# A change to a kernel

A Trainium2 kernel in Tile. Each change is traced through the code before it is run; then its result is given, and at the end why.

## The inputs

From the reference program:

~~~python
D_MODEL = 1024
BATCH = 1
SEQ = 128
DEPTH = 2
DEC_BATCH = 1
DEC_SEQ = 1024
PAST_LEN = 128
GRID_W = 64
N_EVEN = (DEPTH + 1) // 2
N_ODD = DEPTH // 2
CONV_CH = D_MODEL // 2
FOURIER_CH = D_MODEL - CONV_CH
FOURIER_GROUPS = 4
FOURIER_GROUP_CH = FOURIER_CH // FOURIER_GROUPS
SSM_GROUP_CH = 16
SSM_GROUPS = D_MODEL // SSM_GROUP_CH
SSM_STATE = 64
D_FF = ((8 * D_MODEL + 3 * 256 - 1) // (3 * 256)) * 256
N_MOD = 6
RMS_EPS = 1e-6
LAMBDA_RE_MAX = -1e-4
kernel_name = 'bidir_conv_fourier_s5_prefix_dit'
_drawn_inputs = setup_inputs
def setup_inputs(seed: int = 0) -> dict:
    key = jax.random.key(seed)
    ks = jax.random.split(key, 24)
    f32 = jnp.float32
    def nrm(k, shape, s):
        return s * jax.random.normal(k, shape, f32)
    G, P, Hg = SSM_GROUPS, SSM_STATE, SSM_GROUP_CH
    lam_shape = (N_ODD, 2, G, P)
    return {
        'x_prompt': nrm(ks[0], (BATCH, SEQ, D_MODEL), 1.0),
        'x_sample': nrm(ks[1], (DEC_BATCH, DEC_SEQ, D_MODEL), 1.0),
        'state_ssm': nrm(ks[2], (DEC_BATCH, N_ODD, 2, G, P, 2), 0.5),
        'c': nrm(ks[3], (DEC_BATCH, D_MODEL), 1.0),
        'c_ctx': nrm(ks[4], (D_MODEL,), 1.0),
        'w_ada': nrm(ks[5], (DEPTH, D_MODEL, N_MOD * D_MODEL), 0.5 * D_MODEL ** -0.5),
        'b_ada': nrm(ks[6], (DEPTH, N_MOD * D_MODEL), 0.02),
        'norm1_g': 1.0 + nrm(ks[7], (DEPTH, D_MODEL), 0.02),
        'norm2_g': 1.0 + nrm(ks[8], (DEPTH, D_MODEL), 0.02),
        'final_g': 1.0 + nrm(ks[9], (D_MODEL,), 0.02),
        'w_in_mix': nrm(ks[10], (N_EVEN, D_MODEL, 3 * CONV_CH + FOURIER_CH), D_MODEL ** -0.5),
        'w_conv': nrm(ks[11], (N_EVEN, 3, CONV_CH), 3 ** -0.5),
        'w_out_mix': nrm(ks[12], (N_EVEN, CONV_CH + FOURIER_CH, D_MODEL), (CONV_CH + FOURIER_CH) ** -0.5),
        'ssm_lambda_re': -0.5 + nrm(ks[13], lam_shape, 0.01),
        'ssm_lambda_im': math.pi * jnp.arange(P, dtype=f32) + nrm(ks[14], lam_shape, 0.01),
        'ssm_log_step': jax.random.uniform(ks[15], (N_ODD, 2, G), f32, math.log(1e-3), math.log(1e-1)),
        'ssm_b_re': nrm(ks[16], (N_ODD, 2, G, P, Hg), (2 * Hg) ** -0.5),
        'ssm_b_im': nrm(ks[17], (N_ODD, 2, G, P, Hg), (2 * Hg) ** -0.5),
        'ssm_c_re': nrm(ks[18], (N_ODD, 2, G, Hg, P), (2 * P) ** -0.5),
        'ssm_c_im': nrm(ks[19], (N_ODD, 2, G, Hg, P), (2 * P) ** -0.5),
        'ssm_d': nrm(ks[20], (N_ODD, D_MODEL), 1.0),
        'w_glu': nrm(ks[21], (N_ODD, D_MODEL, 2 * D_MODEL), D_MODEL ** -0.5),
        'w_ffn_in': nrm(ks[22], (DEPTH, D_MODEL, 2 * D_FF), D_MODEL ** -0.5),
        'w_ffn_out': nrm(ks[23], (DEPTH, D_FF, D_MODEL), D_FF ** -0.5),
    }
def setup_inputs(seed=0):
    import zlib
    import numpy as np
    out = dict(_drawn_inputs(seed))
    spreads = {}
    factors = {'norm1_g': 2.916,
     'norm2_g': 7.542,
     'final_g': 8.098,
     'ssm_lambda_re': 20.704,
     'ssm_c_re': 21.6,
     'state_ssm': 8.0,
     'ssm_c_im': 8.0}
    for name, (base, spread) in spreads.items():
        noise = np.random.default_rng([zlib.crc32(name.encode()), seed]).standard_normal(out[name].shape)
        drawn = base * np.exp(spread * noise) if base else spread * noise
        out[name] = __import__('jax').numpy.asarray(drawn.astype(out[name].dtype))
    for name, factor in factors.items():
        out[name] = (out[name] * factor).astype(out[name].dtype)
    return out
~~~

## The kernel

This version passes the check below. Parts that the changes do not touch are left out, as marked.

~~~python
import math
from contextlib import ExitStack
import numpy as np
import concourse.bass as bass
import concourse.tile as tile
from concourse import mybir
from concourse.masks import make_identity
from concourse._compat import with_exitstack
F32 = mybir.dt.float32
F32R = mybir.dt.float32r
I32 = mybir.dt.int32
AF = mybir.ActivationFunctionType
OP = mybir.AluOpType
PSUM = bass.MemoryType.PSUM
DRAM = bass.MemoryType.DRAM
D = 1024
NF = D // 128
LAT = 1024
CTX = 128
TOK = LAT + CTX
CW = 384
NCH = TOK // CW
DFF = 2816
NH = DFF // 128
GRID = 64
EPS = 1e-6
T8 = 8
NC_LAT = LAT // T8
NC_CTX = CTX // T8
UW = NC_CTX + 1 + NC_LAT
W = UW + 1
LX = NC_CTX + 1
SLOT = 8 * W
def segs(ch):
    lo, hi = ch * CW, (ch + 1) * CW
    out = []
    if lo < LAT:
        out.append((lo, min(hi, LAT), 0))
    if hi > LAT:
        out.append((max(lo, LAT), hi, 1))
    return out
# ... lines 42 to 48 left out
    y_prompt, y_sample, new_state, stop_after=None, dbg=None,
):
    nc = tc.nc
    V, S, G, PE = nc.vector, nc.scalar, nc.gpsimd, nc.tensor
    uid = [0]
    def nm(p):
        uid[0] += 1
        return f"{p}{uid[0]}"
    const = ctx.enter_context(tc.tile_pool(name="const", bufs=1))
    dram = ctx.enter_context(tc.tile_pool(name="dram", bufs=1, space=DRAM))
    psp = ctx.enter_context(tc.tile_pool(name="psp", bufs=1, space=PSUM))
    wp = ctx.enter_context(tc.tile_pool(name="wp", bufs=2))
    xp = ctx.enter_context(tc.tile_pool(name="xp", bufs=8))
    sqp = ctx.enter_context(tc.tile_pool(name="sqp", bufs=3))
    rqp = ctx.enter_context(tc.tile_pool(name="rqp", bufs=16))
    def bank(p="mm"):
        return psp.tile([128, 512], F32, tag="mm", name=nm(p), bufs=6)
    def aux(p="ax"):
        return psp.tile([128, 512], F32, tag="ax", name=nm(p), bufs=2)
    def xtile(p="x"):
        return xp.tile([128, TOK], F32, tag="x", name=nm(p))
    ident = const.tile([128, 128], F32, name="ident")
    make_identity(nc, ident)
    ones = const.tile([128, 1], F32, name="ones")
    V.memset(ones, 1.0)
    vec_a = const.tile([128, 96], F32, name="vec_a")
    vec_b = const.tile([128, 64], F32, name="vec_b")
    modt = [const.tile([128, 48, 2], F32, name=f"modt{l}") for l in range(2)]
    scale_t = [const.tile([128, 4, 8, 2], F32, name=f"scalet{l}") for l in range(2)]
    cond = const.tile([128, 8, 32], F32, name="cond")
    sel = const.tile([128, 2], F32, name="sel")
    N1, N2, FG, WC = 0, 16, 32, 40
    NVB = 52
    def load_w(src, k0, nk, c0, ncol):
        raw = wp.tile([128, 1024], F32, tag="wraw", name=nm("wraw"))
        r3 = raw[:, :nk * ncol].rearrange("p (k c) -> p k c", k=nk)
        nc.sync.dma_start(r3, src[k0 * 128:(k0 + nk) * 128, c0:c0 + ncol].rearrange("(k p) c -> p k c", p=128))
        hi = wp.tile([128, 1024], F32R, tag="whi", name=nm("whi"))
        lo = wp.tile([128, 1024], F32R, tag="wlo", name=nm("wlo"))
        n = nk * ncol
        S.activation(hi[:, :n], raw[:, :n], AF.Copy)
        V.tensor_sub(lo[:, :n], raw[:, :n], hi[:, :n].bitcast(F32))
        return (hi[:, :n].rearrange("p (k c) -> p k c", k=nk), lo[:, :n].rearrange("p (k c) -> p k c", k=nk))
    def mm3(ps, w, wk, wc, xs, start, stop):
        wh = w[0][:, wk, wc:wc + 128]
        wl = w[1][:, wk, wc:wc + 128]
        PE.matmul(ps, wh, xs[0], start=start, stop=False)
        PE.matmul(ps, wh, xs[1], start=False, stop=False)
        PE.matmul(ps, wl, xs[0], start=False, stop=stop)
    def gemm_tile(w, wc, h, ch):
        ps = bank()
        for k in range(NF):
            mm3(ps[:, :CW], w, k, wc, h[k][ch], k == 0, k == NF - 1)
        return ps[:, :CW]
    class Pools:
        def __init__(self, hp, act, tmp, nt=4, na=24, ns=0):
            self.hp, self.act, self.tmp, self.nt, self.na, self.ns = hp, act, tmp, nt, na, ns
        def a(self, p, dt=F32):
            return self.act.tile([128, CW], dt, tag="a", name=nm(p), bufs=self.na)
        def h(self, p, dt=F32):
            return self.hp.tile([128, CW], dt, tag="h", name=nm(p), bufs=48)
        def s(self, p, dt=F32):
            return self.act.tile([128, CW], dt, tag="s", name=nm(p), bufs=self.ns) if self.ns else self.a(p, dt)
        def t(self, p):
            return self.tmp.tile([128, CW], F32, tag="tmp", name=nm(p), bufs=self.nt)
        def pair(self, p, src, lo_eng=None, alloc=None):
            alloc = alloc or self.h
            hi, lo = alloc(p + "h", F32R), alloc(p + "l", F32R)
            S.activation(hi, src, AF.Copy)
            (lo_eng or V).tensor_sub(lo, src, hi.bitcast(F32))
            return hi, lo
    def rsqrt(v, n):
        i1 = rqp.tile([128, 12], I32, tag="rq", name=nm("rq"))
        i2 = rqp.tile([128, 12], I32, tag="rq", name=nm("rq"))
        a = rqp.tile([128, 12], F32, tag="rq", name=nm("rq"))
        V.tensor_scalar(i1[:, :n], v.bitcast(I32), 1, None, op0=OP.arith_shift_right)
        V.tensor_scalar(i2[:, :n], i1[:, :n], -1.0, 1597463007.0, op0=OP.mult, op1=OP.add)
        y = i2[:, :n].bitcast(F32)
        for _ in range(4):
            V.tensor_mul(a[:, :n], y, y)
            V.scalar_tensor_tensor(a[:, :n], a[:, :n], -0.5, v, op0=OP.mult, op1=OP.mult)
            V.scalar_tensor_tensor(y, a[:, :n], 1.5, y, op0=OP.add, op1=OP.mult)
        return y
    class Norm:
        def __init__(self, P):
            self.P, self.r = P, {}
            self.ssq = [sqp.tile([128, CW], F32, tag="ssq", name=nm("ssq")) for _ in range(NCH)]
        def add(self, xt, f, ch):
            lo, hi = ch * CW, (ch + 1) * CW
            if f == 0:
                S.activation(self.ssq[ch], xt[:, lo:hi], AF.Square)
            else:
                sq = self.P.t("sq")
                S.activation(sq, xt[:, lo:hi], AF.Square)
                G.tensor_add(self.ssq[ch], self.ssq[ch], sq)
            if f == NF - 1:
                self.rstd(ch)
        def rstd(self, ch):
            ps = aux("nst")
            for j in range(3):
                PE.matmul(ps[:, j:j + 1], self.ssq[ch][:, j * 128:(j + 1) * 128], ones, start=True, stop=True)
            v = rqp.tile([128, 12], F32, tag="rq", name=nm("v"))
            V.tensor_scalar(v[:, :3], ps[:, :3], 1.0 / D, EPS, op0=OP.mult, op1=OP.add)
            self.r[ch] = rsqrt(v[:, :3], 3)
        def scale(self, ch):
            return spread(self.r[ch])
    def spread(r):
        rb = aux("nrb")
        for j in range(3):
            PE.transpose(rb[:, j * 128:(j + 1) * 128], r[:, j:j + 1].to_broadcast([128, 128]), ident)
        return rb
    def modulated(P, rb, ch, xs, l, which, h):
        sc = scale_t[l]
        lo, hi = ch * CW, (ch + 1) * CW
        for f in range(NF):
            t = P.t("t")
            V.tensor_mul(t, xs[f][:, lo:hi], rb[:, :CW])
            for a, b, s in segs(ch):
                S.activation(t[:, a - lo:b - lo], t[:, a - lo:b - lo], AF.Identity,
                             scale=sc[:, which, f, s:s + 1], bias=modt[l][:, 24 * which + f, s:s + 1])
            h[f][ch] = P.pair("h", t, G if f % 2 else V)
    def newh():
        return [[None] * NCH for _ in range(NF)]
    def vectors(P):
# ... lines 173 to 192 left out
    def ada_slice(P, l, s, eng=None):
        ps = aux("ada")
# ... lines 195 to 206 left out
    def ada_load(pool, l, s):
        raw = pool.tile([128, 8, 128], F32, tag="araw", name=nm("araw"), bufs=1)
        nc.scalar.dma_start(raw, w_ada[l, :, s * 128:s * 128 + 128].rearrange("(k p) c -> p k c", p=128))
        return raw
    def ada_block(P, l, s, raw):
        ps = aux("ada")
        for k in range(8):
            j = k % 4
            PE.matmul(ps[32 * j:32 * j + 32, :128], cond[:, k, :], raw[:, k, :], start=(k < 4), stop=(k >= 4))
        row = P.t("arow")[:, :128]
        S.activation(row, ps[:, :128], AF.Copy)
        po = aux("adat")
        PE.matmul(po[:, 0:2], row, sel, start=True, stop=True)
        V.tensor_scalar(modt[l][:, s, :], po[:, 0:2], vec_a[:, 48 * l + s:48 * l + s + 1], None, op0=OP.add)
    def ada_scale(l, which):
        V.tensor_scalar(scale_t[l][:, which], modt[l][:, 24 * which + 8:24 * which + 16, :], 1.0, None, op0=OP.add)
        g0 = (N1 if which == 0 else N2) + 8 * l
        V.tensor_mul(scale_t[l][:, which], scale_t[l][:, which],
                     vec_b[:, g0:g0 + 8, None].to_broadcast([128, 8, 2]))
    def gate(l, which, f, s):
        return modt[l][:, 24 * which + 16 + f, s:s + 1]
    sgn_col = const.tile([128, 1], F32, name="sgn_col")
    nc.scalar.dma_start(sgn_col, dft_edge)
    def mixer(P, big, x, h, norm2):
        def bslot(p):
            return big.tile([128, TOK], F32, tag="b", name=nm(p))
        small = P.tmp.tile([128, 256], F32, tag="dsm", name="dsm", bufs=1)
        nc.scalar.dma_start(small, dft_small)
        z = []
        zps = P.tmp.tile([128, 512], F32, tag="zps", name="zps", bufs=1)
        zed = P.tmp.tile([128, 4, 2], F32, tag="zed", name="zed", bufs=1)
        s_l = 1.0 / math.sqrt(LAT * 128)
        def four_in(i):
            w = load_w(w_in_mix[0], 0, NF, 1536 + i * 128, 128)
            ft = bslot("f")
            for ch in range(NCH):
                S.activation(ft[:, ch * CW:(ch + 1) * CW], gemm_tile(w, 0, h, ch), AF.Copy)
            fo = bslot("ff")
            V.tensor_add(fo[:, 1:512], ft[:, 1:512], ft[:, 1023:512:-1])
            V.tensor_copy(fo[:, 0:513:512], ft[:, 0:513:512])
            V.memset(fo[:, 513:514], 0.0)
            V.tensor_sub(fo[:, 514:1025], ft[:, 1:512], ft[:, 1023:512:-1])
            return ft, fo
        def channel_dft(i, ft, fo):
            zt = [P.a("z") for _ in range(3)]
            for g in range(3):
# ... lines 253 to 304 left out
        for half in range(2):
# ... lines 306 to 309 left out
        for i in range(4):
# ... lines 311 to 329 left out
            for ch in range(NCH):
                y[4 + i][ch] = P.pair("y", yf[:, ch * CW:(ch + 1) * CW])
        for ch in range(NCH):
            for o in range(NF):
                w = load_w(w_out_mix[0], 0, NF, o * 128, 128)
                update(x, o, ch, gemm_tile(w, 0, y, ch), 0, 0)
                norm2.add(x[o], o, ch)
    def update(x, o, ch, ps, l, which):
        for a, b, s in segs(ch):
            V.scalar_tensor_tensor(x[o][:, a:b], ps[:, a - ch * CW:b - ch * CW], gate(l, which, o, s),
                                   x[o][:, a:b], op0=OP.mult, op1=OP.add)
    def ffn(P, l, x, h, norm_next, steps=None, nsteps=0, at_end=None, per_chunk=None):
        hid = {}
        done = [0.0, 0.0]
        def pump(work):
            done[0] += work
            while steps is not None and done[1] < nsteps * min(1.0, done[0] / (NH * NCH * 2 * 24 + NH * NF * NCH * 3)):
                done[1] += 1
                next(steps, None)
        def inner(j):
            wg = load_w(w_ffn_in[l], 0, NF, j * 128, 128)
            wu = load_w(w_ffn_in[l], 0, NF, DFF + j * 128, 128)
            hid[j] = []
            for ch in range(NCH):
                sg = P.t("sg")
                S.activation(sg, gemm_tile(wg, 0, h, ch), AF.Silu)
                pump(24)
                V.tensor_mul(sg, sg, gemm_tile(wu, 0, h, ch))
                hid[j].append(P.pair("hid", sg, alloc=P.a))
                pump(24)
        def outer(j0, last):
            ws = [load_w(w_ffn_out[l], j0, 2, q * 512, 512) for q in range(2)]
            order = [(o, ch) for ch in range(NCH) for o in range(NF)] if last else \
                    [(o, ch) for o in range(NF) for ch in range(NCH)]
            for o, ch in order:
                ps = bank()[:, :CW]
                for i in range(2):
                    mm3(ps, ws[o // 4], i, (o % 4) * 128, hid[j0 + i][ch], i == 0, i == 1)
                update(x, o, ch, ps, l, 1)
                if last:
                    norm_next.add(x[o], o, ch)
                    if o == 3 and ch and per_chunk:
                        per_chunk(ch - 1)
                pump(6)
            hid.pop(j0), hid.pop(j0 + 1)
        for j in range(NH):
            inner(j)
            if j >= 2 and j % 2 == 0:
                outer(j - 2, False)
        if steps is not None:
            for _ in steps:
                pass
        if at_end:
            at_end()
        outer(NH - 2, True)
    rho = const.tile([128, 64], F32, name="rho")
    e_d = dram.tile([8, 2, 128, 1024], F32, name="e_d")
    f_d = dram.tile([8, 2, 128, 1024], F32, name="f_d")
    t_d = dram.tile([8, 2, 128, 8 * W], F32, name="t_d")
    m_d = dram.tile([8, 16, T8, 8, 128], F32, name="m_d")
    u_d = dram.tile([8, 128, T8, UW], F32, name="u_d")
    yd_d = dram.tile([8, 128, T8, UW], F32, name="yd_d")
    x_d = dram.tile([8, 128, TOK], F32, name="x_d")
    def exp_poly(P, x, n):
        def t(p, dt=F32):
            return P.s(p, dt)[:, :n]
# ... lines 396 to 398 left out
        V.tensor_scalar(k, xc, 1.4426950408889634, 12582912.0, op0=OP.mult, op1=OP.add)
# ... lines 400 to 403 left out
        cs = [1.0 / math.factorial(i) for i in range(8)]
        V.tensor_scalar(p, r, cs[7], None, op0=OP.mult)
# ... lines 406 to 409 left out
        V.tensor_scalar(k, k, 127.0, 8388608.0, op0=OP.add, op1=OP.mult)
        V.tensor_copy(ki, k)
        V.scalar_tensor_tensor(p, p, 1.0, ki.bitcast(F32), op0=OP.add, op1=OP.mult)
        return p
    def sincos(P, a, n):
        def t(p):
            return P.s(p)[:, :n]
# ... lines 417 to 436 left out
        V.tensor_scalar(sn, z, c_s[8], None, op0=OP.mult)
# ... lines 438 to 441 left out
        V.scalar_tensor_tensor(sn, sn, 1.0, r, op0=OP.add, op1=OP.mult)
        V.tensor_scalar(cn, z, c_c[9], None, op0=OP.mult)
# ... lines 444 to 447 left out
        V.tensor_scalar(cn, cn, 1.0, None, op0=OP.add)
        return sn, cn
    def state_layout(dst0, dst1, dup):
        ps = aux("sl")
        PE.transpose(ps[:, :128], dup, ident)
        V.tensor_copy(dst0, ps[0:64, 0:64])
        V.tensor_copy(dst1, ps[64:128, 64:128])
    class Tables:
        def __init__(self, pool):
            def t(n, k):
                return pool.tile([128, k, 64], F32, name=n, bufs=1)
            self.pf = [t("pf0", 10), t("pf1", 10)]
            self.pe = [t("pe0", 8), t("pe1", 8)]
            self.t2 = [t("t20", 8), t("t21", 8)]
            self.w = [t("w0", 1), t("w1", 1)]
        def build(self, P, pool):
            def sm(p, k=1):
                return pool.tile([128, k, 64], F32, tag=p, name=nm(p), bufs=1)
            lam = []
            for i, src in enumerate((ssm_lambda_re, ssm_lambda_im)):
                dup = pool.tile([128, 128], F32, tag="dup", name=nm("dup"), bufs=2)
# ... lines 469 to 538 left out
            yield
    def cmul(dst, a, b, c, d, tmp, op):
        V.tensor_mul(dst, a, b)
        V.tensor_mul(tmp, c, d)
        V.tensor_tensor(dst, dst, tmp, op=op)
    def table_steps(P, pool, tb):
        dcol = pool.tile([64, 32], F32, name="dcol", bufs=1)
        idb = pool.tile([64, 16], F32, name="idb", bufs=1)
# ... lines 547 to 550 left out
        def wt(p):
            return pool.tile([128, CW], F32, tag="wt", name=nm(p), bufs=4)
        def fetch(f):
            raw, nat = [], []
            for i in range(2):
                br = pool.tile([128, 8, 16], F32, tag=f"br{i}", name=nm("br"), bufs=1)
# ... lines 557 to 566 left out
        def prepare(f, raw, nat):
# ... lines 568 to 571 left out
            for i in range(2):
                ctt = pool.tile([128, 8, 16], F32, tag=f"ct{i}", name=nm("ct"), bufs=1)
                S.activation(ctt.rearrange("p g c -> p (g c)"), ps[:, 128 * i:128 * i + 128], AF.Copy)
                ct.append(ctt)
                bb.append(pool.tile([128, 8, 16], F32, tag=f"bb{i}", name=nm("bb"), bufs=1))
# ... lines 577 to 581 left out
        def batch(f, q, ct, bb):
            g0, l0 = 8 * f + 2 * q, 2 * q
            B = [bb[i][:, l0:l0 + 2, :, None].to_broadcast([128, 2, 16, 8]) for i in range(2)]
            C = [ct[i][:, l0:l0 + 2, None, :].to_broadcast([128, 2, 10, 16]) for i in range(2)]
# ... lines 586 to 619 left out
            def level(k):
                n = min(2 ** k, W - 2 ** k)
                o = 2 ** k
                cb = [t2[i][:, :, k:k + 1].to_broadcast([128, 2, n]) for i in range(2)]
                tmp = P.s("tm")[:, :2 * n].rearrange("p (g c) -> p g c", g=2)
                cmul(tt[0][:, :, o:o + n], tt[0][:, :, 0:n], cb[0], tt[1][:, :, 0:n], cb[1], tmp, OP.subtract)
                cmul(tt[1][:, :, o:o + n], tt[1][:, :, 0:n], cb[0], tt[0][:, :, 0:n], cb[1], tmp, OP.add)
# ... lines 627 to 680 left out
    class S5In:
        def __init__(self, pool, x, norm):
            self.pool, self.x, self.norm = pool, x, norm
            self.us = [pool.tile([128, SLOT], F32, tag=tag, name=nm("u"), bufs=S5.BUFS[tag])[:, :T8 * UW]
                       .rearrange("p (t c) -> p t c", t=T8) for tag in ("D", "D", "D", "D", "re", "re", "re", "tp")]
            for f in range(NF):
                self.last = G.memset(self.us[f][:, :, NC_CTX:LX], 0.0)
        def chunk(self, ch, then=None):
            lo, hi = ch * CW, (ch + 1) * CW
            rb = self.norm.scale(ch)
            for f in range(NF):
                t = self.pool.tile([128, CW], F32, tag="t", name=nm("t"), bufs=4)
                V.tensor_mul(t, self.x[f][:, lo:hi], rb[:, :CW])
                for a, b, s in segs(ch):
                    c0 = 0 if s else LX + a // T8
                    S.activation(self.us[f][:, :, c0:c0 + (b - a) // T8],
                                 t[:, a - lo:b - lo].rearrange("p (c t) -> p t c", t=T8), AF.Identity,
                                 scale=scale_t[1][:, 0, f, s:s + 1], bias=modt[1][:, f, s:s + 1])
                if ch == NCH - 1:
                    nc.sync.dma_start(u_d[f], self.us[f])
                    if f < 2:
                        then(f)
    class S5:
        def __init__(self, P, pools, x):
            self.P, self.pools, self.x = P, pools, x
            self.fin = [P.tmp.tile([128, 64], F32, name=f"fin{i}", bufs=1) for i in range(2)]
            self.fz = [[P.tmp.tile([128, 1024], F32, name=f"fz{d}{i}", bufs=1) for i in range(2)] for d in range(2)]
            for i in range(2):
                V.memset(self.fz[0][i][64:128], 0.0)
                V.memset(self.fz[1][i][0:64], 0.0)
            self.st, self.tab, self.u, self.m, self.d0, self.zp = {}, {}, {}, {}, {}, {}
            self.smask = P.tmp.tile([128, W], F32, name="smask", bufs=1)
            G.memset(self.smask, 1.0)
            G.memset(self.smask[:, 0:1], 0.0)
            G.memset(self.smask[0:64, LX:LX + 1], 0.0)
            G.memset(self.smask[64:128, NC_LAT + 1:NC_LAT + 2], 0.0)
            self.h0 = [P.tmp.tile([128, 2, 64], F32, name=f"h0{i}", bufs=1) for i in range(2)]
            nat = P.t("nat")[:, :128].rearrange("p (s r) -> p s r", r=2)
            nc.scalar.dma_start(nat, state_ssm[0, 0].rearrange("d g p r -> (d g) p r"))
            for i in range(2):
                dup = P.t("dup")[:, :128]
                for q in range(2):
                    S.activation(dup[:, 64 * q:64 * q + 64], nat[:, :, i], AF.Copy)
                G.memset(self.h0[i], 0.0)
                state_layout(self.h0[i][0:64, 1, :], self.h0[i][64:128, 0, :], dup)
        BUFS = {"U": 3, "T": 4, "d0": 2, "D": 4, "re": 3, "tp": 1, "yz": 4}
        def t(self, tag, p):
            return self.pools[0 if tag in ("D", "re", "tp") else 1].tile([128, SLOT], F32, tag=tag, name=nm(p),
                                                                         bufs=self.BUFS[tag])
        @staticmethod
        def g3(t, w=W):
            return t[:, :8 * w].rearrange("p (g c) -> p g c", g=8)
        def load_tables(self, f):
            e, tt = [], []
            for i in range(2):
                et = wp.tile([128, 1024], F32, tag=("wraw", "whi")[i], name=nm("E"))
                nc.sync.dma_start(et, e_d[f, i])
                e.append(et)
            for i in range(2):
                ttt = self.t("T", "T")
                nc.sync.dma_start(ttt, t_d[f, i])
                tt.append(ttt)
            self.tab[f] = e, tt
        def load_in(self, f):
            u = self.t("U", "U")
            nc.sync.dma_start(self.g3(u, UW), bass.AP(tensor=u_d.tensor, offset=u_d[f].offset,
                                                      ap=[[UW, 128], [16 * T8 * UW, 8], [1, UW]]))
            self.u[f] = self.g3(u, UW)
        def load_out(self, f):
            m = wp.tile([128, 1024], F32, tag="wlo", name=nm("M"))
            nc.sync.dma_start(m, m_d[f].rearrange("c t g n -> (c t) (g n)"))
            for d in range(2):
                for i in range(2):
                    nc.sync.dma_start(self.fz[d][i][64 * d:64 * d + 64], f_d[f, i, 64 * d:64 * d + 64])
            self.m[f] = m
        def decay(self, f):
            d0 = self.t("d0", "d0")
            for g in range(8):
                S.activation(self.g3(d0)[:, g, :], self.smask, AF.Copy, scale=rho[:, 8 * f + g:8 * f + g + 1])
            self.d0[f] = d0
        def front(self, f):
            u3 = self.u[f]
            e, tt = self.tab.pop(f)
            ds = [self.t("D", "D") for _ in range(2)]
            for i in range(2):
                d3 = self.g3(ds[i])
                for b0, nb in ((0, 3), (3, 3), (6, 2)):
                    ps = bank("S")
                    for j in range(nb):
                        g = b0 + j
                        PE.matmul(ps[0:64, j * UW:(j + 1) * UW], e[i][:, g * 128:g * 128 + 64], u3[:, g, :],
                                  start=True, stop=True)
                        PE.matmul(ps[64:128, j * UW:(j + 1) * UW], e[i][:, g * 128 + 64:g * 128 + 128],
                                  u3[:, g, ::-1], start=True, stop=True)
                    S.activation(d3[:, b0:b0 + nb, 1:W], ps[:, :nb * UW].rearrange("p (g c) -> p g c", g=nb), AF.Copy)
                S.activation(d3[:, :, 0], self.h0[i][:, 0, 8 * f:8 * f + 8], AF.Copy)
                S.activation(d3[0:64, :, LX], self.h0[i][0:64, 1, 8 * f:8 * f + 8], AF.Copy)
            self.st[f] = [tt, ds]
        def rot(self, tt, a, b, op_re, op_im):
            re, tmp = self.t("re", "re"), self.t("tp", "tp")
            V.tensor_mul(re, tt[0], a)
            V.tensor_mul(tmp, tt[1], b)
            V.tensor_tensor(re, re, tmp, op=op_re)
            V.tensor_mul(b, tt[0], b)
            V.tensor_mul(a, tt[1], a)
            V.tensor_tensor(b, b, a, op=op_im)
            return re, b
        def scan(self, f):
            tt, ds = self.st[f]
            d0 = self.d0.pop(f)
            r = self.rot(tt, ds[0], ds[1], OP.add, OP.subtract)
            for i in range(2):
                V.tensor_tensor_scan(r[i], d0, r[i], 0.0, op0=OP.mult, op1=OP.add)
            z = self.rot(tt, r[0], r[1], OP.subtract, OP.add)
            self.st[f] = z
        def back(self, f):
            z, u3, m = self.st.pop(f), self.u.pop(f), self.m.pop(f)
            yt = self.t("yz", "y")
            for b0, nb in ((0, 3), (3, 3), (6, 2)):
                ps = bank("Y")
                for j in range(nb):
                    g = b0 + j
                    cs = slice(g * 128, (g + 1) * 128)
                    out = ps[:, j * UW:(j + 1) * UW]
                    PE.matmul(out, m[:, cs], u3[:, g, :], start=True, stop=False)
                    for i in range(2):
                        z3 = self.g3(z[i])
                        PE.matmul(out, self.fz[0][i][:, cs], z3[:, g, 0:UW], start=False, stop=False)
                        PE.matmul(out, self.fz[1][i][:, cs], z3[:, g, UW - 1::-1], start=False, stop=(i == 1))
                S.activation(yt[:, b0 * UW:(b0 + nb) * UW], ps[:, :nb * UW], AF.Copy)
            nc.scalar.dma_start(bass.AP(tensor=yd_d.tensor, offset=yd_d[f].offset,
                                        ap=[[UW, 128], [16 * T8 * UW, 8], [1, UW]]), self.g3(yt, UW))
            for i in range(2):
                S.activation(self.fin[i][0:64, 8 * f:8 * f + 8], self.g3(z[i])[0:64, :, NC_CTX], AF.Copy)
                S.activation(self.fin[i][64:128, 8 * f:8 * f + 8], self.g3(z[i])[64:128, :, W - 1], AF.Copy)
            zp = self.t("yz", "zp")
            nc.gpsimd.dma_start(zp[:, :8 * UW], yd_d[f].rearrange("p t n -> p (t n)"))
            self.zp[f] = zp
        def gelu(self, f):
            zt = xtile("z")
            zv = self.g3(self.zp.pop(f), UW)
            S.activation(zt[:, :LAT].rearrange("p (t c) -> p t c", t=T8), zv[:, :, LX:], AF.Gelu_apprx_tanh)
            S.activation(zt[:, LAT:].rearrange("p (t c) -> p t c", t=T8), zv[:, :, :NC_CTX], AF.Gelu_apprx_tanh)
            return zt
        def early(self):
            self.load_tables(0)
            self.load_tables(1)
            self.load_out(0)
            self.decay(0)
            self.decay(1)
        def spill(self, f):
            xs = self.t("yz", "xs")
            for a, b in ((0, LAT), (LAT, TOK)):
                G.tensor_scalar(xs[:, a:b].rearrange("p (t c) -> p t c", t=T8),
                                self.x[f][:, a:b].rearrange("p (c t) -> p t c", t=T8), 1.0, 0.0, op0=OP.mult, op1=OP.add)
            nc.gpsimd.dma_start(x_d[f], xs[:, :TOK])
        def run(self, after):
            z = []
            self.front(0)
            for f in range(NF):
                self.scan(f)
                if f + 1 < NF:
                    self.front(f + 1)
                if f + 2 < NF:
                    self.load_tables(f + 2)
                    self.load_in(f + 2)
                if f:
                    self.back(f - 1)
                    self.load_out(f)
                if f + 2 < NF:
                    self.decay(f + 2)
                if f > 1:
                    z.append(self.gelu(f - 2))
                with tc.issue_after(after.ins if hasattr(after, "ins") else after):
                    self.spill(f)
            self.back(NF - 1)
            z += [self.gelu(f) for f in (NF - 2, NF - 1)]
            return z
    def states_out(P, fin):
        st = P.t("st")[0:64, :256].rearrange("g (d p r) -> g d p r", d=2, r=2)
        for i in range(2):
            ps = aux("fin")
            PE.transpose(ps[:64, :128], fin[i], ident)
            V.tensor_copy(st[:, :, :, i], ps[:64, :128].rearrange("g (d p) -> g d p", d=2))
        nc.sync.dma_start(new_state[0, 0].rearrange("d g p r -> g d (p r)"),
                          st.rearrange("g d p r -> g d (p r)"))
    def glu(P, z, x, norm):
        for ch in range(NCH):
            for i in range(NF):
                wg = load_w(w_glu[0], 0, NF, D + i * 128, 128)
                wa = load_w(w_glu[0], 0, NF, i * 128, 128)
                sg = P.t("sg")
                S.activation(sg, gemm_tile(wg, 0, z, ch), AF.Sigmoid)
                pa = gemm_tile(wa, 0, z, ch)
                lo = ch * CW
                for a, b, s in segs(ch):
                    V.scalar_tensor_tensor(sg[:, a - lo:b - lo], pa[:, a - lo:b - lo], gate(1, 0, i, s),
                                           sg[:, a - lo:b - lo], op0=OP.mult, op1=OP.mult)
                V.tensor_add(x[i][:, lo:lo + CW], x[i][:, lo:lo + CW], sg)
                norm.add(x[i], i, ch)
    def final_out(P, op, norm, x):
        for ch in range(NCH):
            r = norm.r[ch]
            lo = ch * CW
            for half in range(2):
                pss = [bank("fo") for _ in range(3)]
                for q in range(4):
                    f = 4 * half + q
                    t = P.t("t")
                    V.tensor_scalar(t, x[f][:, lo:lo + CW], vec_b[:, FG + f:FG + f + 1], None, op0=OP.mult)
                    for j in range(3):
                        PE.transpose(pss[j][:, q * 128:(q + 1) * 128], t[:, j * 128:(j + 1) * 128], ident)
                for j in range(3):
                    o = op.tile([128, 512], F32, tag="o", name=nm("o"))
                    if j == 1:
                        V.tensor_scalar(o, pss[j], r[:, j:j + 1], None, op0=OP.mult)
                    else:
                        S.activation(o, pss[j], AF.Copy, scale=r[:, j:j + 1])
                    b = 3 * ch + j
                    cs = slice(half * 512, half * 512 + 512)
                    if b < 8:
                        nc.sync.dma_start(y_sample[0].rearrange("(c t) d -> t c d", t=T8)[b, :, cs], o)
                    else:
                        for t in range(T8):
                            nc.sync.dma_start(y_prompt[0].rearrange("(c t) d -> t c d", t=T8)[t, :, cs],
                                              o[16 * t:16 * t + 16, :])
    x = [xtile() for _ in range(NF)]
    with ExitStack() as right:
        hp = right.enter_context(tc.tile_pool(name="hp", bufs=1, side="right", reuse_waits="tile"))
        with tc.tile_pool(name="act0", bufs=1, reuse_waits="tile") as act, \
                tc.tile_pool(name="tmp0", bufs=2, reuse_waits="tile") as tmp0, tc.tile_pool(name="big0", bufs=5, reuse_waits="tile") as big0:
            P = Pools(hp, act, tmp0, 3)
            vectors(P)
            raws = []
            v9 = rqp.tile([128, 12], F32, tag="rq", name="v9")
# ... lines 916 to 924 left out
            for i in range(9):
                sq = big0.tile([128, TOK], F32, tag="b", name=nm("sq"))
# ... lines 927 to 942 left out
            ada_scale(0, 0)
            h = newh()
            for ch in range(NCH):
                modulated(P, spread(r9[:, 3 * ch:3 * ch + 3]), ch, x, 0, 0, h)
            n2 = Norm(P)
            mixer(P, big0, x, h, n2)
            if stop_after == "mixer":
                for f in range(NF):
                    nc.sync.dma_start(dbg[f], x[f])
                return
            h = newh()
            for ch in range(NCH):
                modulated(P, n2.scale(ch), ch, x, 0, 1, h)
        with tc.tile_pool(name="act1", bufs=1, reuse_waits="tile") as act, \
                tc.tile_pool(name="tmp1", bufs=2, reuse_waits="tile") as tmp1, tc.tile_pool(name="tab", bufs=1, reuse_waits="tile") as tab:
            P = Pools(hp, act, tmp1, 3, 18, 5)
            n3 = Norm(P)
            tb = Tables(tab)
            def fill():
                with tc.tile_pool(name="tb0", bufs=5, reuse_waits="tile") as tb0:
                    yield from tb.build(P, tb0)
                with tc.tile_pool(name="wk", bufs=1, reuse_waits="tile") as wk:
                    g = table_steps(P, wk, tb)
                    yield from g
                    ada_scale(1, 0)
                    ada_scale(1, 1)
                    yield
            s5 = {}
            def at_end():
                right.pop_all().close()
                s5["big"] = right.enter_context(tc.tile_pool(name="big1", bufs=1, side="right", reuse_waits="tile"))
                s5["in"] = S5In(s5["big"], x, n3)
            def per_chunk(ch):
                s5["in"].chunk(ch)
            ffn(P, 0, x, h, n3, fill(), 500, at_end, per_chunk)
            if stop_after == "ffn0":
                for f in range(NF):
                    nc.sync.dma_start(dbg[f], x[f])
                return
        with tc.tile_pool(name="big2", bufs=1, reuse_waits="tile") as big2, \
                tc.tile_pool(name="tmp2", bufs=2, reuse_waits="tile") as tmp2:
            P = Pools(None, None, tmp2)
            s5_in = s5["in"]
            s5 = S5(P, (s5["big"], big2), x)
            s5.early()
            s5_in.chunk(NCH - 1, s5.load_in)
            z = s5.run(s5_in.last)
            states_out(P, s5.fin)
    with tc.tile_pool(name="hp1", bufs=1, side="right", reuse_waits="tile") as hp, \
            tc.tile_pool(name="act2", bufs=1, reuse_waits="tile") as act, tc.tile_pool(name="tmp3", bufs=2, reuse_waits="tile") as tmp3, \
            tc.tile_pool(name="outp", bufs=6, reuse_waits="tile") as outp:
        P = Pools(hp, act, tmp3)
        zz = newh()
# ... lines 996 to 998 left out
        for f in range(NF):
            for ch in (1, 2):
                zz[f][ch] = P.pair("z", z[f][:, ch * CW:(ch + 1) * CW])
            nc.gpsimd.dma_start(x[f], x_d[f])
        n4 = Norm(P)
        glu(P, zz, x, n4)
        if stop_after == "glu":
            for f in range(NF):
                nc.sync.dma_start(dbg[f], x[f])
            return
        h = newh()
        for ch in range(NCH):
            modulated(P, n4.scale(ch), ch, x, 1, 1, h)
        n5 = Norm(P)
        ffn(P, 1, x, h, n5)
        final_out(P, outp, n5, x)
def dft_constants():
    n = np.arange(128)
    ang = 2.0 * np.pi * ((n[:, None] * n[None, :]) % 128) / 128.0
    small = np.concatenate([np.cos(ang), np.sin(ang)], axis=1).astype(np.float32)
    m = np.arange(512)
    ang = 2.0 * np.pi * ((m[:, None] * m[None, :]) % LAT) / float(LAT)
    edge = np.where(n % 2 == 0, 1.0, -1.0)[:, None]
    return {
        "dft_small": small,
        "dft_cos": np.cos(ang).astype(np.float32),
        "dft_sin": np.sin(ang).astype(np.float32),
        "dft_edge": np.ascontiguousarray(edge).astype(np.float32),
    }
_INS = ['x_prompt', 'x_sample', 'state_ssm', 'c', 'c_ctx', 'w_ada', 'b_ada', 'norm1_g', 'norm2_g', 'final_g',
        'w_in_mix', 'w_conv', 'w_out_mix', 'ssm_lambda_re', 'ssm_lambda_im', 'ssm_log_step',
        'ssm_b_re', 'ssm_b_im', 'ssm_c_re', 'ssm_c_im', 'ssm_d', 'w_glu', 'w_ffn_in', 'w_ffn_out']
_OUTS = [('y_prompt', (1, 128, 1024)), ('y_sample', (1, 1024, 1024)), ('new_state', (1, 1, 2, 64, 64, 2))]
def kernel(**inputs):
# ... lines 1033 to 1037 left out
    for name, a in data:
        arrays[f"in_{name}_dram"] = a
        args[name] = nc.dram_tensor(f"in_{name}_dram", a.shape, mybir.dt.from_np(a.dtype), kind="ExternalInput").ap()
    for name, shape in _OUTS:
        args[name] = nc.dram_tensor(f"out_{name}_dram", shape, F32, kind="ExternalOutput").ap()
# ... lines 1043 to 1047 left out
~~~

## The check

Each version is built for the chip and then run in the instruction-level simulator with its race detector on. The run must end, and the outputs must be finite and agree with the reference within bounds. A version can fail by a data race, a semaphore race, a deadlock, NaN or inf, wrong values, a read of memory that it has not written, or a refusal by the build. The simulator fills memory that was never written with NaN and refuses most reads of bytes that still belong to an earlier tile. Tile gives a tile its slot at its first write; tiles of one tag take their slots in the order in which the code first writes them, while other ready work may be reordered; a deadlock over slots is found when the kernel is built.

## Change 1, to the kernel above

~~~diff
--- before.py
+++ after.py
@@ -124,7 +124,7 @@
         V.tensor_scalar(i1[:, :n], v.bitcast(I32), 1, None, op0=OP.arith_shift_right)
         V.tensor_scalar(i2[:, :n], i1[:, :n], -1.0, 1597463007.0, op0=OP.mult, op1=OP.add)
         y = i2[:, :n].bitcast(F32)
-        for _ in range(4):
+        for _ in range(3):
             V.tensor_mul(a[:, :n], y, y)
             V.scalar_tensor_tensor(a[:, :n], a[:, :n], -0.5, v, op0=OP.mult, op1=OP.mult)
             V.scalar_tensor_tensor(y, a[:, :n], 1.5, y, op0=OP.add, op1=OP.mult)
@@ -137,16 +137,16 @@
             lo, hi = ch * CW, (ch + 1) * CW
             if f == 0:
                 S.activation(self.ssq[ch], xt[:, lo:hi], AF.Square)
-            else:
-                sq = self.P.t("sq")
-                S.activation(sq, xt[:, lo:hi], AF.Square)
+                return
+            sq = self.P.s("sq")
+            S.activation(sq, xt[:, lo:hi], AF.Square)
+            if f < NF - 1:
                 G.tensor_add(self.ssq[ch], self.ssq[ch], sq)
-            if f == NF - 1:
-                self.rstd(ch)
-        def rstd(self, ch):
+                return
             ps = aux("nst")
             for j in range(3):
-                PE.matmul(ps[:, j:j + 1], self.ssq[ch][:, j * 128:(j + 1) * 128], ones, start=True, stop=True)
+                for part in (self.ssq[ch], sq):
+                    PE.matmul(ps[:, j:j + 1], part[:, j * 128:(j + 1) * 128], ones, start=part is not sq, stop=part is sq)
             v = rqp.tile([128, 12], F32, tag="rq", name=nm("v"))
             V.tensor_scalar(v[:, :3], ps[:, :3], 1.0 / D, EPS, op0=OP.mult, op1=OP.add)
             self.r[ch] = rsqrt(v[:, :3], 3)
@@ -227,7 +227,7 @@
         return modt[l][:, 24 * which + 16 + f, s:s + 1]
     sgn_col = const.tile([128, 1], F32, name="sgn_col")
     nc.scalar.dma_start(sgn_col, dft_edge)
-    def mixer(P, big, x, h, norm2):
+    def mixer(P, big, x, h, norm2, hn):
         def bslot(p):
             return big.tile([128, TOK], F32, tag="b", name=nm(p))
         small = P.tmp.tile([128, 256], F32, tag="dsm", name="dsm", bufs=1)
@@ -334,6 +334,9 @@
                 w = load_w(w_out_mix[0], 0, NF, o * 128, 128)
                 update(x, o, ch, gemm_tile(w, 0, y, ch), 0, 0)
                 norm2.add(x[o], o, ch)
+                if ch and o == 1:
+                    modulated(P, norm2.scale(ch - 1), ch - 1, x, 0, 1, hn)
+        modulated(P, norm2.scale(NCH - 1), NCH - 1, x, 0, 1, hn)
     def update(x, o, ch, ps, l, which):
         for a, b, s in segs(ch):
             V.scalar_tensor_tensor(x[o][:, a:b], ps[:, a - ch * CW:b - ch * CW], gate(l, which, o, s),
@@ -701,19 +704,25 @@
                     if f < 2:
                         then(f)
     class S5:
-        def __init__(self, P, pools, x):
-            self.P, self.pools, self.x = P, pools, x
-            self.fin = [P.tmp.tile([128, 64], F32, name=f"fin{i}", bufs=1) for i in range(2)]
-            self.fz = [[P.tmp.tile([128, 1024], F32, name=f"fz{d}{i}", bufs=1) for i in range(2)] for d in range(2)]
-            for i in range(2):
-                V.memset(self.fz[0][i][64:128], 0.0)
-                V.memset(self.fz[1][i][0:64], 0.0)
+        def __init__(self, pool, x):
+            self.pools, self.x = [pool], x
             self.st, self.tab, self.u, self.m, self.d0, self.zp = {}, {}, {}, {}, {}, {}
-            self.smask = P.tmp.tile([128, W], F32, name="smask", bufs=1)
+            self.smask = pool.tile([128, W], F32, name="smask", bufs=1)
             G.memset(self.smask, 1.0)
             G.memset(self.smask[:, 0:1], 0.0)
             G.memset(self.smask[0:64, LX:LX + 1], 0.0)
             G.memset(self.smask[64:128, NC_LAT + 1:NC_LAT + 2], 0.0)
+            for f in range(2):
+                self.load_tables(f)
+                self.decay(f)
+        def begin(self, P, pool):
+            self.P = P
+            self.pools.append(pool)
+            self.fin = [P.tmp.tile([128, 64], F32, name=f"fin{i}", bufs=1) for i in range(2)]
+            self.fz = [[P.tmp.tile([128, 1024], F32, name=f"fz{d}{i}", bufs=1) for i in range(2)] for d in range(2)]
+            for i in range(2):
+                S.activation(self.fz[0][i][64:128], ones[64:128].to_broadcast([64, 1024]), AF.Copy, scale=0.0)
+                S.activation(self.fz[1][i][0:64], ones[0:64].to_broadcast([64, 1024]), AF.Copy, scale=0.0)
             self.h0 = [P.tmp.tile([128, 2, 64], F32, name=f"h0{i}", bufs=1) for i in range(2)]
             nat = P.t("nat")[:, :128].rearrange("p (s r) -> p s r", r=2)
             nc.scalar.dma_start(nat, state_ssm[0, 0].rearrange("d g p r -> (d g) p r"))
@@ -723,9 +732,10 @@
                     S.activation(dup[:, 64 * q:64 * q + 64], nat[:, :, i], AF.Copy)
                 G.memset(self.h0[i], 0.0)
                 state_layout(self.h0[i][0:64, 1, :], self.h0[i][64:128, 0, :], dup)
+            self.load_out(0)
         BUFS = {"U": 3, "T": 4, "d0": 2, "D": 4, "re": 3, "tp": 1, "yz": 4}
         def t(self, tag, p):
-            return self.pools[0 if tag in ("D", "re", "tp") else 1].tile([128, SLOT], F32, tag=tag, name=nm(p),
+            return self.pools[tag in ("U", "yz")].tile([128, SLOT], F32, tag=tag, name=nm(p),
                                                                          bufs=self.BUFS[tag])
         @staticmethod
         def g3(t, w=W):
@@ -822,12 +832,6 @@
             S.activation(zt[:, :LAT].rearrange("p (t c) -> p t c", t=T8), zv[:, :, LX:], AF.Gelu_apprx_tanh)
             S.activation(zt[:, LAT:].rearrange("p (t c) -> p t c", t=T8), zv[:, :, :NC_CTX], AF.Gelu_apprx_tanh)
             return zt
-        def early(self):
-            self.load_tables(0)
-            self.load_tables(1)
-            self.load_out(0)
-            self.decay(0)
-            self.decay(1)
         def spill(self, f):
             xs = self.t("yz", "xs")
             for a, b in ((0, LAT), (LAT, TOK)):
@@ -864,7 +868,7 @@
             V.tensor_copy(st[:, :, :, i], ps[:64, :128].rearrange("g (d p) -> g d p", d=2))
         nc.sync.dma_start(new_state[0, 0].rearrange("d g p r -> g d (p r)"),
                           st.rearrange("g d p r -> g d (p r)"))
-    def glu(P, z, x, norm):
+    def glu(P, z, x, norm, hn):
         for ch in range(NCH):
             for i in range(NF):
                 wg = load_w(w_glu[0], 0, NF, D + i * 128, 128)
@@ -878,32 +882,34 @@
                                            sg[:, a - lo:b - lo], op0=OP.mult, op1=OP.mult)
                 V.tensor_add(x[i][:, lo:lo + CW], x[i][:, lo:lo + CW], sg)
                 norm.add(x[i], i, ch)
-    def final_out(P, op, norm, x):
-        for ch in range(NCH):
-            r = norm.r[ch]
-            lo = ch * CW
-            for half in range(2):
-                pss = [bank("fo") for _ in range(3)]
-                for q in range(4):
-                    f = 4 * half + q
-                    t = P.t("t")
-                    V.tensor_scalar(t, x[f][:, lo:lo + CW], vec_b[:, FG + f:FG + f + 1], None, op0=OP.mult)
-                    for j in range(3):
-                        PE.transpose(pss[j][:, q * 128:(q + 1) * 128], t[:, j * 128:(j + 1) * 128], ident)
+                if ch and i == 1:
+                    modulated(P, norm.scale(ch - 1), ch - 1, x, 1, 1, hn)
+        modulated(P, norm.scale(NCH - 1), NCH - 1, x, 1, 1, hn)
+    def final_out(P, op, norm, x, ch):
+        r = norm.r[ch]
+        lo = ch * CW
+        for half in range(2):
+            pss = [bank("fo") for _ in range(3)]
+            for q in range(4):
+                f = 4 * half + q
+                t = P.t("t")
+                V.tensor_scalar(t, x[f][:, lo:lo + CW], vec_b[:, FG + f:FG + f + 1], None, op0=OP.mult)
                 for j in range(3):
-                    o = op.tile([128, 512], F32, tag="o", name=nm("o"))
-                    if j == 1:
-                        V.tensor_scalar(o, pss[j], r[:, j:j + 1], None, op0=OP.mult)
-                    else:
-                        S.activation(o, pss[j], AF.Copy, scale=r[:, j:j + 1])
-                    b = 3 * ch + j
-                    cs = slice(half * 512, half * 512 + 512)
-                    if b < 8:
-                        nc.sync.dma_start(y_sample[0].rearrange("(c t) d -> t c d", t=T8)[b, :, cs], o)
-                    else:
-                        for t in range(T8):
-                            nc.sync.dma_start(y_prompt[0].rearrange("(c t) d -> t c d", t=T8)[t, :, cs],
-                                              o[16 * t:16 * t + 16, :])
+                    PE.transpose(pss[j][:, q * 128:(q + 1) * 128], t[:, j * 128:(j + 1) * 128], ident)
+            for j in range(3):
+                o = op.tile([128, 512], F32, tag="o", name=nm("o"))
+                if j == 1:
+                    V.tensor_scalar(o, pss[j], r[:, j:j + 1], None, op0=OP.mult)
+                else:
+                    S.activation(o, pss[j], AF.Copy, scale=r[:, j:j + 1])
+                b = 3 * ch + j
+                cs = slice(half * 512, half * 512 + 512)
+                if b < 8:
+                    nc.sync.dma_start(y_sample[0].rearrange("(c t) d -> t c d", t=T8)[b, :, cs], o)
+                else:
+                    for t in range(T8):
+                        nc.sync.dma_start(y_prompt[0].rearrange("(c t) d -> t c d", t=T8)[t, :, cs],
+                                          o[16 * t:16 * t + 16, :])
     x = [xtile() for _ in range(NF)]
     with ExitStack() as right:
         hp = right.enter_context(tc.tile_pool(name="hp", bufs=1, side="right", reuse_waits="tile"))
@@ -945,14 +951,13 @@
             for ch in range(NCH):
                 modulated(P, spread(r9[:, 3 * ch:3 * ch + 3]), ch, x, 0, 0, h)
             n2 = Norm(P)
-            mixer(P, big0, x, h, n2)
+            hn = newh()
+            mixer(P, big0, x, h, n2, hn)
+            h = hn
             if stop_after == "mixer":
                 for f in range(NF):
                     nc.sync.dma_start(dbg[f], x[f])
                 return
-            h = newh()
-            for ch in range(NCH):
-                modulated(P, n2.scale(ch), ch, x, 0, 1, h)
         with tc.tile_pool(name="act1", bufs=1, reuse_waits="tile") as act, \
                 tc.tile_pool(name="tmp1", bufs=2, reuse_waits="tile") as tmp1, tc.tile_pool(name="tab", bufs=1, reuse_waits="tile") as tab:
             P = Pools(hp, act, tmp1, 3, 18, 5)
@@ -971,6 +976,7 @@
             def at_end():
                 right.pop_all().close()
                 s5["big"] = right.enter_context(tc.tile_pool(name="big1", bufs=1, side="right", reuse_waits="tile"))
+                s5["run"] = S5(s5["big"], x)
                 s5["in"] = S5In(s5["big"], x, n3)
             def per_chunk(ch):
                 s5["in"].chunk(ch)
@@ -982,9 +988,8 @@
         with tc.tile_pool(name="big2", bufs=1, reuse_waits="tile") as big2, \
                 tc.tile_pool(name="tmp2", bufs=2, reuse_waits="tile") as tmp2:
             P = Pools(None, None, tmp2)
-            s5_in = s5["in"]
-            s5 = S5(P, (s5["big"], big2), x)
-            s5.early()
+            s5, s5_in = s5["run"], s5["in"]
+            s5.begin(P, big2)
             s5_in.chunk(NCH - 1, s5.load_in)
             z = s5.run(s5_in.last)
             states_out(P, s5.fin)
@@ -1001,17 +1006,15 @@
                 zz[f][ch] = P.pair("z", z[f][:, ch * CW:(ch + 1) * CW])
             nc.gpsimd.dma_start(x[f], x_d[f])
         n4 = Norm(P)
-        glu(P, zz, x, n4)
+        h = newh()
+        glu(P, zz, x, n4, h)
         if stop_after == "glu":
             for f in range(NF):
                 nc.sync.dma_start(dbg[f], x[f])
             return
-        h = newh()
-        for ch in range(NCH):
-            modulated(P, n4.scale(ch), ch, x, 1, 1, h)
         n5 = Norm(P)
-        ffn(P, 1, x, h, n5)
-        final_out(P, outp, n5, x)
+        ffn(P, 1, x, h, n5, per_chunk=lambda ch: final_out(P, outp, n5, x, ch))
+        final_out(P, outp, n5, x, NCH - 1)
 def dft_constants():
     n = np.arange(128)
     ang = 2.0 * np.pi * ((n[:, None] * n[None, :]) % 128) / 128.0
~~~

### Trace

1. Hunks in order.
- `rsqrt`: Newton trips go from 4 to 3; tag `rq`.
- `Norm.add`: `sq` comes from `P.s` (tag `s`, or `a` when `ns` is 0). At f = 7 two matmuls per column go into an `ax` bank, in place of the GpSimd add.
- `mixer`: takes `hn`; `modulated` runs for chunk ch−1 at o = 1 and for chunk 2 at the end; tags `h`, `tmp`, `ax`.
- `S5.__init__`: `smask` moves to the passed pool; `load_tables(0..1)` (tags `wraw`, `whi`, `T`) and `decay(0..1)` (tag `d0`) move here.
- `begin`: `fin`, `fz`, `h0`, `load_out(0)`; the `fz` halves are zeroed on ScalarE.
- `S5.t`: `U` and `yz` go to `pools[1]`; the rest, now with `T` and `d0`, go to `pools[0]`.
- `early` is removed.
- `glu`: `modulated` is interleaved as in `mixer`; `final_out` takes one chunk.
- Driver: `S5(...)` is built in `at_end`; `begin` follows `ffn`; `final_out` becomes `per_chunk` of the second `ffn`.

2. `rsqrt`. Do three trips suffice? The bit-trick seed is off by about 3.4e-2. The fp32 rounding of an integer near 1.6e9 adds about 128/2^23 = 1.5e-5. Each trip gives e → 1.5e²: 1.7e-3, then 4.6e-6, then 3e-11. The last figure is under fp32 rounding.

3. `Norm.add`, accumulation. For j = 0: `ssq` with `start=True`, then `sq` with `start=False, stop=True`, both onto `ps[:, 0:1]`. Then j = 1 and j = 2 do the same. Can the start at j = 1 spoil column 0? The Trainium skill, page "PSUM — Partial Sum Buffer", states that a first matmul clears the written-bits of the bank and not the data, and that matmuls complete in program order. Group 0 is finished before group 1 starts. `ssq` holds f = 0..6 and `sq` holds f = 7, so all eight squares are summed. The removed `G.tensor_add` carried the dependence on the last square; the PE now reads `sq` itself.

4. `Norm.add`, slots of `sq`. In the first `ffn`, `Pools(hp, act, tmp1, 3, 18, 5)` gives tag `s` with 5 slots, and `for _ in steps: pass` drains the table work before the last `outer`. In the second `ffn`, tag `a` has 24 slots and the last `outer` holds `hid[20]` and `hid[21]`, 2 × 3 × 2 = 12 tiles. Each `sq` is freed by the add or the matmuls right after it. The use of tag `a` inside `mixer` lies partly in left-out lines.

5. `mixer` and `glu`, tag `h` with 48 slots. At ch = 1, o = 1, `modulated` asks for 8 × 2 = 16 tiles. At worst `y` holds all 48. The last reader of `y[k][0]` is `gemm_tile(w, 0, y, 0)` at o = 7, which comes earlier and needs nothing from `hn`, so 16 slots come free. At ch = 2 the slots of `y[k][1]` serve, and at the end those of `y[k][2]`. `norm2.r[ch-1]` is set at f = 7 of that chunk, and columns 0:384 of `x` are final by then. `glu` repeats the count with `zz`. The lines writing `y[0..3]` and `zz[f][0]` are left out.

6. Space of `big1`. UW = 16 + 1 + 128 = 145, W = 146, SLOT = 1168 floats = 4672 B. Tags D 4, re 3, tp 1, T 4, d0 2 make 14 × 4672 = 65408 B. Tag `t` adds 4 × 1536 = 6144 B, and `smask` 584 B, 608 when padded to 32. The total is 72160 B. `right.pop_all().close()` has just freed `hp`, 48 × 1536 = 73728 B on the same side. The pool fits with 1568 B to spare, and `big2` shrinks.

7. Moved reads in `S5.__init__`. `e_d`, `t_d` and `rho` are written by the table code, in left-out lines, which is drained ahead of `at_end()`. `smask` is written by four memsets before `decay`. `self.pools[False]` is `big1`. `U` and `yz` are first asked for by `load_in`, after `begin` has appended `big2`.

8. `load_tables` against `load_w`. `wp` has `bufs=2`, and `load_tables` writes `et = wp.tile([128, 1024], F32, tag=("wraw", "whi")[i], ...)`. Code order at the end of the first `ffn`:
- `at_end()` → `load_tables(0)`: E00 in `wraw`, E01 in `whi`.
- `load_tables(1)`: E10 in `wraw`, E11 in `whi`. Both slots of both tags are now taken.
- `outer(20, True)` → `ws = [load_w(w_ffn_out[l], j0, 2, q * 512, 512) for q in range(2)]`; q = 0 needs a `wraw` tile and a `whi` tile.

Can `outer`'s `raw` take a slot ahead of the E tiles? Tiles of one tag are first written in code order, so `raw` comes after E00 and E10 and waits for one of them to be released.

9. Who releases them? E00 is read only in `front(0)`: `PE.matmul(ps[0:64, ...], e[i][:, g * 128:g * 128 + 64], u3[:, g, :], ...)`. E10 is read only in `front(1)`. The chain backwards:
- `u3 = self.u[0]` is loaded by `load_in(0)` from `u_d`.
- `u_d[0]` is written by `nc.sync.dma_start(u_d[f], self.us[f])` in `chunk(2)`.
- `us[f]` is written from `self.x[f]` times `self.norm.scale(ch)`.
- `n3.r[ch]` comes from `norm_next.add` after `update(x, o, ch, ps, l, 1)` in `outer(20, True)`.
- that `ps` comes from `mm3(ps, ws[o // 4], ...)`, and `ws[0]` is made from `raw`.

So `raw` waits on `front(0)`, and `front(0)` waits on `raw`. `front(1)` closes the same loop through `u_d[1]`, and `whi` is blocked alike by E01 and E11. In the earlier version `early()` ran after `ffn` returned, when no `load_w` lay between the E loads and `front`. The cycle holds on every schedule.

10. `begin`. `S.activation(..., ones[64:128].to_broadcast([64, 1024]), AF.Copy, scale=0.0)` reads an SBUF column written by `V.memset(ones, 1.0)` and gives 1 × 0 = 0 on the same partitions as its output. `load_out(0)` fills the other halves of `fz` and takes one `wlo` slot, which is free once `outer` is done.

11. `final_out` as `per_chunk`. It is called at o = 3 of ch = 1 and ch = 2 for chunks 0 and 1, then once for chunk 2; b runs 0..8, covering every output block. It takes 3 of the 6 `mm` banks per half, and the `ps` of the current trip is already consumed by `update`. `n5.r[0]` is set at o = 7 of ch = 0. Its reads of `x` lie in columns that later updates do not write.

12. Weighing. Steps 2 to 7, 10 and 11 close on the printed lines, the space sum by a margin of 1568 B. Steps 8 and 9 give a slot cycle on `wraw` and `whi` that is certain. A cycle over slots is found when the kernel is built, before any value is computed. The forecast is a deadlock at the first `load_w` of `outer(20, True)` in layer 0.

Verdict before the run: it deadlocks (chance of passing: 3 in 100).

### Result

The version deadlocked.

~~~text
DeadlockException: Deadlock detected!
Tile wraw2783_15853 (needed by I-15854, InstDMACopy from kernel.py::85) is waiting for a slot of tag 'wraw' of pool 'wp' (bufs=2); all of that tag's slots are held by E2765_15803, E2770_15820.
Tile d02909_16474 (needed by I-16475, InstActivation from kernel.py::769) is waiting for a slot of tag 'd0' of pool 'big1' (bufs=2); all of that tag's slots are held by d02769_15811, d02774_15828.
Tile T2906_16468 (needed by I-16469, InstDMACopy from kernel.py::751) is waiting for a slot of tag 'T' of pool 'big1' (bufs=4); all of that tag's slots are held by T2767_15807, T2768_15809, T2772_15824, T2773_15826.
If the tiles on a line above must be live at the same time, raise bufs= for their tag or give some of them another tag.
  line 1046, in kernel: with tile.TileContext(nc) as tc:
~~~

## Trying a fix

Steps 8 and 9 found this fault. `wraw2783`, asked for at line 85 in `load_w`, waits in pool `wp` (bufs=2) behind `E2765` and `E2770`. The lines for `d02909` and `T2906` are later requests of `run`, stalled because the fronts and scans never release their holders.

~~~diff
--- before.py
+++ after.py
@@ -714,5 +714,5 @@
             G.memset(self.smask[64:128, NC_LAT + 1:NC_LAT + 2], 0.0)
             for f in range(2):
-                self.load_tables(f)
+                self.load_t(f)
                 self.decay(f)
         def begin(self, P, pool):
@@ -733,4 +733,6 @@
                 G.memset(self.h0[i], 0.0)
                 state_layout(self.h0[i][0:64, 1, :], self.h0[i][64:128, 0, :], dup)
+            for f in range(2):
+                self.load_e(f)
             self.load_out(0)
         BUFS = {"U": 3, "T": 4, "d0": 2, "D": 4, "re": 3, "tp": 1, "yz": 4}
@@ -741,15 +743,21 @@
         def g3(t, w=W):
             return t[:, :8 * w].rearrange("p (g c) -> p g c", g=8)
-        def load_tables(self, f):
-            e, tt = [], []
+        def load_e(self, f):
+            e = []
             for i in range(2):
                 et = wp.tile([128, 1024], F32, tag=("wraw", "whi")[i], name=nm("E"))
                 nc.sync.dma_start(et, e_d[f, i])
                 e.append(et)
+            self.tab.setdefault(f, [None, None])[0] = e
+        def load_t(self, f):
+            tt = []
             for i in range(2):
                 ttt = self.t("T", "T")
                 nc.sync.dma_start(ttt, t_d[f, i])
                 tt.append(ttt)
-            self.tab[f] = e, tt
+            self.tab.setdefault(f, [None, None])[1] = tt
+        def load_tables(self, f):
+            self.load_e(f)
+            self.load_t(f)
         def load_in(self, f):
             u = self.t("U", "U")
~~~

The four E tiles now come after every `load_w` of the first `ffn`, so `outer(20, True)` gets its slots and the fronts can follow. The T and `d0` tiles stay early in `big1`, whose size of 72160 B is unchanged, and `run` keeps its order of E before T. What remains is a fault that the deadlock hid: the new use of tag `a` in `mixer`, or the moved chunks. The counts on the printed lines speak against both. Chance of passing: 85 in 100.

The patched version passed the check.

The pass confirms that moving the four E loads behind the last `outer` cures the fault; the patched version was not run on a chip. It gives up their early start; T and `decay` keep theirs. A separate E tag would need 16384 B. "the fronts and scans never release their holders": only `scan` reads T and `d0`. "speak against both": `mixer`'s tag `a` rests partly on left-out lines.

## Why change 1 failed

By the rule stated in the check, tiles of one tag are first written in code order. A streaming load placed behind tiles that fill its tag therefore waits until one of them is released, and here that release depended on the load itself. In the earlier kernel `early()` ran after `ffn` returned, with no printed `load_w` between the E loads and `front`.

On a chip. The build stops while the instructions are being ordered, so no program exists and nothing reaches a chip.

The trace in hindsight. Steps 8 and 9 decided it. One detail of step 7 is false: `load_in` asks only for tag `U`, and `yz` is first asked for by `spill(0)` in `run`; both come after `begin`, so the conclusion of the step stands. The `whi` block of step 9 is not named in the message, and goes with the same move. The patched version leaves the other hunks as they were, so its pass shows that, in the simulator and within the bounds of the check, the three Newton trips, the two-matmul sum, the `h` slots and the space of `big1` hold together; none was tested alone. Steps 4, 5 and 7 rested partly on left-out lines and said so; step 12 is therefore false where it says that steps 2 to 7 close on the printed lines.

To carry over. When a load is hoisted earlier and its tiles share a tag with a streaming loader, count the slots it holds at the new place, and follow the last reader of each held tile backwards to see whether it depends on a later tile of that tag.
